# Reordering the input-projection slots of both layers: the value projection of the neighbourhood group moves ahead of the rotary query and key projections

A Trainium2 kernel in raw Bass, reviewed for correctness before it was run.

## The reference

~~~python
import jax
import jax.numpy as jnp
from jax import lax
import numpy as np
D_MODEL = 1024
BATCH = 1
SEQ = 512
DEPTH = 2
GRID_W = 64
CTX_LEN = 256
HEAD_DIM = 64
N_GROUPS = 4
GROUP_WIDTH = D_MODEL // N_GROUPS
MIX_WIDTH = N_GROUPS * GROUP_WIDTH
N_HEADS = GROUP_WIDTH // HEAD_DIM
N_KV_HEADS = N_HEADS // 2
KV_WIDTH = N_KV_HEADS * HEAD_DIM
WIN = 128
BLOCK = 128
NA_ROWS = 8
NA_COLS = 16
HGRN_CHUNK = 64
D_FF = 256 * ((8 * D_MODEL // 3 + 255) // 256)
CONV_W = 3
ROPE_BASE = 10000.0
ALPHA = (2 * DEPTH) ** 0.25
BETA = (8 * DEPTH) ** -0.25
EPS = 1e-6
IN_SPLIT = (GROUP_WIDTH, KV_WIDTH, KV_WIDTH,
            GROUP_WIDTH, KV_WIDTH, KV_WIDTH,
            GROUP_WIDTH, GROUP_WIDTH, GROUP_WIDTH, GROUP_WIDTH, GROUP_WIDTH,
            GROUP_WIDTH, GROUP_WIDTH, GROUP_WIDTH)
IN_WIDTH = sum(IN_SPLIT)
kernel_name = 'hybrid_parallel_groups_dit_block'
def _layer_norm(x, g, b):
    xf = x.astype(jnp.float32)
    mu = jnp.mean(xf, -1, keepdims=True)
    var = jnp.mean(jnp.square(xf - mu), -1, keepdims=True)
    return ((xf - mu) * lax.rsqrt(var + EPS) * g + b).astype(x.dtype)
def _rms_norm(x, g):
    xf = x.astype(jnp.float32)
    return (xf * lax.rsqrt(jnp.mean(jnp.square(xf), -1, keepdims=True) + EPS) * g).astype(x.dtype)
def _heads(a):
    return a.reshape(a.shape[0], a.shape[1], -1, HEAD_DIM)
def _split_cols(p):
    return jnp.split(p, np.cumsum(IN_SPLIT)[:-1].tolist(), axis=-1)
def _axial_rope_tables(n):
    t = jnp.arange(n)
    pos = jnp.stack([t // GRID_W, t % GRID_W], -1).astype(jnp.float32)
    n_freq = HEAD_DIM // 4
    inv = ROPE_BASE ** (-jnp.arange(n_freq, dtype=jnp.float32) / n_freq)
    ang = pos[:, :, None] * inv
    return jnp.cos(ang), jnp.sin(ang)
def _rope2d(x, cos, sin):
    B, S, H, D = x.shape
    xa = x.reshape(B, S, H, 2, 2, D // 4)
    x1, x2 = xa[..., 0, :], xa[..., 1, :]
    cs, sn = cos[:, None], sin[:, None]
    out = jnp.stack([x1 * cs - x2 * sn, x2 * cs + x1 * sn], axis=-2)
    return out.reshape(B, S, H, D).astype(x.dtype)
def _dense_attn(q, k, v, sink=None):
    B, T, H, dh = q.shape
    kvh = k.shape[2]
    g = H // kvh
    n_k = k.shape[1]
    s = jnp.einsum('btkgd,bskd->bkgts', q.reshape(B, T, kvh, g, dh), k).astype(jnp.float32) * dh ** -0.5
    if sink is not None:
        s = jnp.concatenate([s, jnp.broadcast_to(sink.astype(jnp.float32).reshape(1, kvh, g, 1, 1), (B, kvh, g, T, 1))], -1)
    p = jax.nn.softmax(s, -1)[..., :n_k].astype(v.dtype)
    return jnp.einsum('bkgts,bskd->btkgd', p, v).reshape(B, T, H * dh)
def _window_attn_latent(q, k, v, k_ctx, v_ctx, sink):
    B, S, H, dh = q.shape
    kvh = k.shape[2]
    g = H // kvh
    nb = S // BLOCK
    n_ctx = k_ctx.shape[1]
    qb = q.reshape(B, nb, BLOCK, kvh, g, dh)
    def band(a):
        ap = jnp.pad(a, ((0, 0), (WIN, WIN), (0, 0), (0, 0))).reshape(B, nb + 2, BLOCK, kvh, dh)
        return jnp.concatenate([ap[:, :-2], ap[:, 1:-1], ap[:, 2:]], axis=2)
    kb, vb = band(k), band(v)
    qpos = jnp.arange(nb)[:, None] * BLOCK + jnp.arange(BLOCK)[None]
    kpos = jnp.arange(nb)[:, None] * BLOCK - WIN + jnp.arange(3 * BLOCK)[None]
    kp = kpos[:, None, :]
    valid = (jnp.abs(qpos[:, :, None] - kp) <= WIN) & (kp >= 0) & (kp < S)
    scale = dh ** -0.5
    s_loc = jnp.einsum('bnqkgd,bnjkd->bkgnqj', qb, kb).astype(jnp.float32) * scale
    s_loc = jnp.where(valid, s_loc, -jnp.inf)
    s_ctx = jnp.einsum('bnqkgd,bckd->bkgnqc', qb, k_ctx).astype(jnp.float32) * scale
    s_sink = jnp.broadcast_to(sink.astype(jnp.float32).reshape(1, kvh, g, 1, 1, 1), (B, kvh, g, nb, BLOCK, 1))
    p = jax.nn.softmax(jnp.concatenate([s_loc, s_ctx, s_sink], -1), axis=-1).astype(v.dtype)
    n_loc = 3 * BLOCK
    o = (jnp.einsum('bkgnqj,bnjkd->bnqkgd', p[..., :n_loc], vb)
         + jnp.einsum('bkgnqc,bckd->bnqkgd', p[..., n_loc:n_loc + n_ctx], v_ctx))
    return o.reshape(B, S, H * dh)
def _global_attn_latent(q, k, v, k_ctx, v_ctx):
    B, S, H, dh = q.shape
    kvh = k.shape[2]
    g = H // kvh
    nb = S // BLOCK
    qb = q.reshape(B, nb, BLOCK, kvh, g, dh).transpose(1, 0, 2, 3, 4, 5)
    k_all = jnp.concatenate([k, k_ctx], 1)
    v_all = jnp.concatenate([v, v_ctx], 1)
    scale = dh ** -0.5
    def one_block(q_blk):
        s = jnp.einsum('bqkgd,bskd->bkgqs', q_blk, k_all).astype(jnp.float32) * scale
        p = jax.nn.softmax(s, -1).astype(v_all.dtype)
        return jnp.einsum('bkgqs,bskd->bqkgd', p, v_all)
    o = lax.map(one_block, qb)
    return o.transpose(1, 0, 2, 3, 4, 5).reshape(B, S, H * dh)
def _neigh_attn_latent(q, k, v, k_ctx, v_ctx, rpb):
    B, S, H, dh = q.shape
    rows = S // GRID_W
    kr = min(NA_ROWS, rows)
    qg = q.reshape(B, rows, GRID_W, H, dh)
    kg = k.reshape(B, rows, GRID_W, H, dh)
    vg = v.reshape(B, rows, GRID_W, H, dh)
    r = jnp.arange(rows)
    r0 = jnp.clip(r - kr // 2, 0, rows - kr)
    row_idx = r0[:, None] + jnp.arange(kr)[None]
    k_nb = kg[:, row_idx]
    v_nb = vg[:, row_idx]
    col = jnp.arange(GRID_W)
    c0 = jnp.clip(col - NA_COLS // 2, 0, GRID_W - NA_COLS)
    col_ok = (col[None] >= c0[:, None]) & (col[None] < c0[:, None] + NA_COLS)
    roff = row_idx - r[:, None] + (NA_ROWS - 1)
    coff = jnp.clip(col[None] - col[:, None], -(NA_COLS - 1), NA_COLS - 1) + (NA_COLS - 1)
    bias = rpb[:, roff[:, None, :, None], coff[None, :, None, :]]
    scale = dh ** -0.5
    s_loc = jnp.einsum('brqhd,brjchd->bhrqjc', qg, k_nb).astype(jnp.float32) * scale + bias.astype(jnp.float32)
    s_loc = jnp.where(col_ok[:, None, :], s_loc, -jnp.inf).reshape(B, H, rows, GRID_W, kr * GRID_W)
    s_ctx = jnp.einsum('brqhd,bthd->bhrqt', qg, k_ctx).astype(jnp.float32) * scale
    p = jax.nn.softmax(jnp.concatenate([s_loc, s_ctx], -1), axis=-1).astype(v.dtype)
    n_loc = kr * GRID_W
    p_loc = p[..., :n_loc].reshape(B, H, rows, GRID_W, kr, GRID_W)
    o = (jnp.einsum('bhrqjc,brjchd->brqhd', p_loc, v_nb)
         + jnp.einsum('bhrqt,bthd->brqhd', p[..., n_loc:], v_ctx))
    return o.reshape(B, S, H * dh)
def _hgrn_scan(q, k, v, logf, s0, with_output):
    B, T, H, DK = q.shape
    DV = v.shape[-1]
    L = HGRN_CHUNK
    n = T // L
    tril = jnp.tril(jnp.ones((L, L), dtype=bool))[None, :, :, None, None]
    def chunks(a):
        return a.reshape(B, n, L, H, a.shape[-1]).swapaxes(0, 1)
    def step(s, inp):
        qc, kc, vc, gc = inp
        b = jnp.cumsum(gc, axis=1)
        b_last = b[:, -1]
        s_new = jnp.exp(b_last)[..., None] * s + jnp.einsum('blhk,blhv->bhkv', kc * jnp.exp(b_last[:, None] - b), vc)
        if not with_output:
            return s_new, None
        o_inter = jnp.einsum('blhk,bhkv->blhv', qc * jnp.exp(b), s)
        diff = b[:, :, None] - b[:, None, :]
        dec = jnp.where(tril, jnp.exp(jnp.where(tril, diff, 0.0)), 0.0)
        a = jnp.sum(qc[:, :, None] * kc[:, None, :] * dec, axis=-1)
        o_intra = jnp.einsum('btsh,bshv->bthv', a, vc)
        return s_new, o_inter + o_intra
    s_fin, o = lax.scan(step, s0, (chunks(q), chunks(k), chunks(v), chunks(logf)))
    if with_output:
        o = o.swapaxes(0, 1).reshape(B, T, H, DV)
    return s_fin, o
def _hgrn_mixer(xs, cs, lb, onorm, need_ctx):
    q_x, i_x, zf_fx, zf_bx, g_x = xs
    q_c, i_c, zf_fc, zf_bc, g_c = cs
    B = q_x.shape[0]
    f32 = jnp.float32
    qh_x, ih_x = _heads(jax.nn.silu(q_x.astype(f32))), _heads(i_x.astype(f32))
    qh_c, ih_c = _heads(jax.nn.silu(q_c.astype(f32))), _heads(i_c.astype(f32))
    def gates(zf, lbd):
        f = lbd + (1.0 - lbd) * jax.nn.sigmoid(zf.astype(f32))
        return _heads(1.0 - f), _heads(jnp.log(f))
    outs_x, outs_c = [], []
    for d, (zf_x, zf_c) in enumerate(((zf_fx, zf_fc), (zf_bx, zf_bc))):
        k_x, lf_x = gates(zf_x, lb[d])
        k_c, lf_c = gates(zf_c, lb[d])
        lat = (qh_x, k_x, ih_x, lf_x)
        con = (qh_c, k_c, ih_c, lf_c)
        if d == 1:
            lat = tuple(a[:, ::-1] for a in lat)
            con = tuple(a[:, ::-1] for a in con)
        s0 = jnp.zeros((B, N_HEADS, HEAD_DIM, HEAD_DIM), f32)
        s_ctx, o_ctx = _hgrn_scan(*con, s0, need_ctx)
        _, o_lat = _hgrn_scan(*lat, s_ctx, True)
        if d == 1:
            o_lat = o_lat[:, ::-1]
            if need_ctx:
                o_ctx = o_ctx[:, ::-1]
        outs_x.append(o_lat)
        outs_c.append(o_ctx)
    def readout(o, gate):
        y = _rms_norm(o, onorm.reshape(N_HEADS, HEAD_DIM).astype(f32))
        y = y.reshape(o.shape[0], o.shape[1], GROUP_WIDTH) * jax.nn.silu(gate.astype(f32))
        return y.astype(gate.dtype)
    out_x = readout(outs_x[0] + outs_x[1], g_x)
    out_c = readout(outs_c[0] + outs_c[1], g_c) if need_ctx else None
    return out_x, out_c
def _token_mixers(px, pc, cos, sin, sink, qk_gain, lb, onorm, rpb, need_ctx):
    (qa, ka, va, qb, kb, vb, qc, ic, fcf, fcb, gc, qd, kd, vd) = _split_cols(px)
    (qa_c, ka_c, va_c, qb_c, kb_c, vb_c, qc_c, ic_c, fcf_c, fcb_c, gc_c, qd_c, kd_c, vd_c) = _split_cols(pc)
    ka_c, va_c = _heads(ka_c), _heads(va_c)
    o_a = _window_attn_latent(_rope2d(_heads(qa), cos, sin), _rope2d(_heads(ka), cos, sin), _heads(va), ka_c, va_c, sink)
    nq = lambda a: _rms_norm(_heads(a), qk_gain[0])
    nk = lambda a: _rms_norm(_heads(a), qk_gain[1])
    kb_c, vb_c = nk(kb_c), _heads(vb_c)
    o_b = _global_attn_latent(_rope2d(nq(qb), cos, sin), _rope2d(nk(kb), cos, sin), _heads(vb), kb_c, vb_c)
    o_c, oc_ctx = _hgrn_mixer((qc, ic, fcf, fcb, gc), (qc_c, ic_c, fcf_c, fcb_c, gc_c), lb, onorm, need_ctx)
    kd_c, vd_c = _heads(kd_c), _heads(vd_c)
    o_d = _neigh_attn_latent(_heads(qd), _heads(kd), _heads(vd), kd_c, vd_c, rpb)
    mix_x = jnp.concatenate([o_a, o_b, o_c, o_d], -1)
    mix_c = None
    if need_ctx:
        mix_c = jnp.concatenate([
            _dense_attn(_heads(qa_c), ka_c, va_c, sink),
            _dense_attn(nq(qb_c), kb_c, vb_c),
            oc_ctx,
            _dense_attn(_heads(qd_c), kd_c, vd_c)], -1)
    return mix_x, mix_c
def _conv_ffn(h, w_up, conv_w, conv_b, w_down):
    u = h @ w_up
    up = jnp.pad(u, ((0, 0), (1, 1), (0, 0)))
    u = up[:, :-2] * conv_w[0] + up[:, 1:-1] * conv_w[1] + up[:, 2:] * conv_w[2] + conv_b
    a, v = jnp.split(u, 2, axis=-1)
    return (jax.nn.silu(a) * v) @ w_down
def setup_inputs(seed: int = 0) -> dict:
    key = jax.random.key(seed)
    ks = jax.random.split(key, 19)
    f32 = jnp.float32
    nrm = lambda k, shape, s: jax.random.normal(k, shape, f32) * s
    return {
        'x': nrm(ks[0], (BATCH, SEQ, D_MODEL), 1.0),
        'c': nrm(ks[1], (BATCH, D_MODEL), 1.0),
        'ctx': nrm(ks[2], (BATCH, CTX_LEN, D_MODEL), 1.0),
        'c_ctx': nrm(ks[3], (D_MODEL,), 1.0),
        'w_mod': nrm(ks[4], (DEPTH, D_MODEL, 6 * D_MODEL), 0.5 * D_MODEL ** -0.5),
        'b_mod': nrm(ks[5], (DEPTH, 6 * D_MODEL), 0.02),
        'w_in': nrm(ks[6], (DEPTH, D_MODEL, IN_WIDTH), D_MODEL ** -0.5),
        'w_out': nrm(ks[7], (DEPTH, MIX_WIDTH, D_MODEL), BETA * MIX_WIDTH ** -0.5),
        'ln_g': 1.0 + nrm(ks[8], (DEPTH, 2, D_MODEL), 0.02),
        'ln_b': nrm(ks[9], (DEPTH, 2, D_MODEL), 0.02),
        'attn_sink': nrm(ks[10], (DEPTH, N_HEADS), 1.0),
        'qk_norm': 1.0 + nrm(ks[11], (DEPTH, 2, HEAD_DIM), 0.02),
        'hgrn_lb_logits': nrm(ks[12], (2, DEPTH, GROUP_WIDTH), 1.0),
        'hgrn_onorm': 1.0 + nrm(ks[13], (DEPTH, GROUP_WIDTH), 0.02),
        'na_rpb': nrm(ks[14], (DEPTH, N_HEADS, 2 * NA_ROWS - 1, 2 * NA_COLS - 1), 0.1),
        'ffn_w_up': nrm(ks[15], (DEPTH, D_MODEL, 2 * D_FF), D_MODEL ** -0.5),
        'ffn_conv_w': nrm(ks[16], (DEPTH, CONV_W, 2 * D_FF), CONV_W ** -0.5),
        'ffn_conv_b': nrm(ks[17], (DEPTH, 2 * D_FF), 0.02),
        'ffn_w_down': nrm(ks[18], (DEPTH, D_FF, D_MODEL), BETA * D_FF ** -0.5),
    }
def reference(x, c, ctx, c_ctx, w_mod, b_mod, w_in, w_out, ln_g, ln_b, attn_sink, qk_norm,
              hgrn_lb_logits, hgrn_onorm, na_rpb, ffn_w_up, ffn_conv_w, ffn_conv_b, ffn_w_down):
    cos, sin = _axial_rope_tables(x.shape[1])
    p_lb = jax.nn.softmax(hgrn_lb_logits.astype(jnp.float32), axis=1)
    lb_all = jnp.cumsum(p_lb, axis=1) - p_lb[:, :1]
    s_c = jax.nn.silu(c)
    s_cc = jax.nn.silu(c_ctx)
    h_x, h_c = x, ctx
    for l in range(DEPTH):
        need_ctx = l < DEPTH - 1
        mod_x = (s_c @ w_mod[l] + b_mod[l])[:, None, :]
        mod_c = s_cc @ w_mod[l] + b_mod[l]
        sa_x, ca_x, ga_x, sf_x, cf_x, gf_x = jnp.split(mod_x, 6, axis=-1)
        sa_c, ca_c, ga_c, sf_c, cf_c, gf_c = jnp.split(mod_c, 6, axis=-1)
        px = (h_x * (1.0 + ca_x) + sa_x) @ w_in[l]
        pc = (h_c * (1.0 + ca_c) + sa_c) @ w_in[l]
        mix_x, mix_c = _token_mixers(px, pc, cos, sin, attn_sink[l], qk_norm[l], lb_all[:, l],
                                     hgrn_onorm[l], na_rpb[l], need_ctx)
        h_x = _layer_norm(ALPHA * h_x + ga_x * (mix_x @ w_out[l]), ln_g[l, 0], ln_b[l, 0])
        f_x = _conv_ffn(h_x * (1.0 + cf_x) + sf_x, ffn_w_up[l], ffn_conv_w[l], ffn_conv_b[l], ffn_w_down[l])
        h_x = _layer_norm(ALPHA * h_x + gf_x * f_x, ln_g[l, 1], ln_b[l, 1])
        if need_ctx:
            h_c = _layer_norm(ALPHA * h_c + ga_c * (mix_c @ w_out[l]), ln_g[l, 0], ln_b[l, 0])
            f_c = _conv_ffn(h_c * (1.0 + cf_c) + sf_c, ffn_w_up[l], ffn_conv_w[l], ffn_conv_b[l], ffn_w_down[l])
            h_c = _layer_norm(ALPHA * h_c + gf_c * f_c, ln_g[l, 1], ln_b[l, 1])
    return h_x
_drawn_inputs = setup_inputs
def setup_inputs(seed=0):
    import zlib
    import numpy as np
    out = dict(_drawn_inputs(seed))
    spreads = {}
    factors = {'ctx': 6.257,
     'c_ctx': 2.754,
     'b_mod': 5.721,
     'attn_sink': 64.0,
     'qk_norm': 8.0,
     'hgrn_lb_logits': 8.0,
     'hgrn_onorm': 47.695,
     'na_rpb': 64.0,
     'ffn_conv_b': 8.0}
    for name, (base, spread) in spreads.items():
        noise = np.random.default_rng([zlib.crc32(name.encode()), seed]).standard_normal(out[name].shape)
        drawn = base * np.exp(spread * noise) if base else spread * noise
        out[name] = jnp.asarray(drawn.astype(out[name].dtype))
    for name, factor in factors.items():
        out[name] = (out[name] * factor).astype(out[name].dtype)
    return out
~~~

## The kernel before

This version passed the check below.

Parts that the change does not touch are left out, as marked.

~~~python
import concourse.bass as bass
from concourse import mybir
from contextlib import ExitStack
import math
D_MODEL, SEQ, CTX, DEPTH = 1024, 512, 256, 2
P = 128
KT = D_MODEL // P
TOK = SEQ + CTX
NLT, NCT = SEQ // P, CTX // P
NT = NLT + NCT
HEADS, HD = 4, 64
D_FF = 256 * ((8 * D_MODEL // 3 + 255) // 256)
FT = D_FF // P
ALPHA = (2 * DEPTH) ** 0.25
EPS = 1e-6
SCALE = HD ** -0.5
NEG = -1e30
LEVELS = 7
GRID_W, NA_ROWS, NA_COLS = 64, 8, 16
BIAS_ROWS = 2 * NA_ROWS - 2
SLOT = 2048
RING = 3
ACT_LEVELS = 3
SECOND_BEHIND = 4
COARSE = 2
KDN = 4
DN_GROUPS = -(-FT // KDN)
QA, KVA, QB, KVB, QC, IC, FCF, FCB, GC, QD, KD, VD = range(12)
FEATURE = (QC, FCF, FCB, QD, KD)
LATENT_ONLY = (QA, QB, QC, GC, QD)
MOD_FIRST = 8
MOD_ORDER = (0, 4, 1, 5, 2, 6, 3, 7)
ENTRANCE = 2
EARLY = 5
def slot_parts(l, s):
    ctx = l + 1 < DEPTH or s not in LATENT_ONLY
    if s in (FCF, FCB):
        return [("feat", b, w) for w in (1, 0) for b in range(2)]
    if s in FEATURE:
        return [("feat", b, w) for w in range(1 + ctx) for b in range(2)]
    return [("tok", p, 0) for p in range(2 + ctx)]
ORDERS = ((QC, GC, IC, QB, KVB, FCF, FCB, QA, KVA, VD, QD, KD),
          (QC, GC, IC, FCF, FCB, QB, QA, KVB, KVA, VD, QD, KD))
PIECES = 4
UNITS = 4 * NT
def mixer_jobs(l):
    whole = lambda s: [(("in", l, s, 0), p) for p in slot_parts(l, s)]
    order = ORDERS[l]
    gate = order.index(FCF)
    own = [p for s in order[:gate] for p in whole(s)]
    if l == 0:
        own = own[:2] + own[4:6] + own[2:4] + own[6:]
    forget = whole(FCF)
    extra = [(("mod", n // 24, n % 24, 0), ("mod", n, 0)) for n in range(MOD_FIRST, 24 + EARLY)] if l == 0 else []
    mixed, n = own[:1], len(own) - 1
    for k, part in enumerate(own[1:]):
        mixed += [part] + extra[k * len(extra) // n:(k + 1) * len(extra) // n]
    if gate == 3:
        mixed += forget[:2]
        early, flow = forget[2:], [p for s in order[gate + 1:] for p in whole(s)]
    else:
        mixed += forget
        early, flow = whole(FCB), [p for s in order[gate + 2:] for p in whole(s)]
    span = lambda p: 5.8 if p[0] == "tok" else 2.9 if p[2] else 5.45
    total = sum(span(p) for _, p in flow)
    jobs, at = [], 0.0
    for i, (key, part) in enumerate(early):
        jobs.append((key, part, [2 * i // len(early) - 2] * PIECES))
    for key, part in flow:
        steps = [at + span(part) * q / PIECES for q in range(PIECES)]
        jobs.append((key, part, [int(t / total * (UNITS + 1)) for t in steps]))
        at += span(part)
    return mixed, jobs
def weight_splits(l):
    own, jobs = mixer_jobs(l)
    order = ORDERS[l]
    begin = {}
    for key, _, at in jobs:
        begin.setdefault(order.index(key[2]), at[0])
    behind, late = {}, {}
    starts = [n for n, (key, _) in enumerate(own) if key[0] == "in"]
    own_slots = sorted({order.index(own[n][0][2]) for n in starts})
    jobs_at = [[n for n in starts if own[n][0][2] == order[at]] for at in own_slots]
    for at in own_slots:
        opening = max(jobs_at[at][0], jobs_at[at - 1][-1]) if at else 1 if l else -1
        behind[opening] = at + 1
    for at in range(own_slots[-1] + 2, len(order)):
        b, need = begin[at - 1], begin[at]
        for q in range(PIECES):
            i = b + 2 if order[at] == QD else b + 1 + (q // 2 if need >= b + 3 else 0)
            late.setdefault(i, []).append((at, q))
    return behind, late
def mods_behind(j):
    return int(0 < j <= 24 - EARLY)
def uses():
    u = [("mod", 0, i, 0) for i in MOD_ORDER]
    u.insert(MOD_FIRST // 2, ("in", 0, ORDERS[0][0], 0))
    for l in range(DEPTH):
        own, beside = mixer_jobs(l)
        behind, late = weight_splits(l)
        if -1 in behind:
            u.append(("in", l, ORDERS[l][behind[-1]], 0))
        for n, (key, _) in enumerate(own):
            u.append(key)
            if n in behind:
                u.append(("in", l, ORDERS[l][behind[n]], 0))
        for i in range(-2, UNITS + 1):
            u += [("in", l, ORDERS[l][at], 0) for at, _ in late.get(i, [])]
            u += [key for key, _, at in beside if i in at]
        u += [("out", l, n, g) for n in range(2) for g in range(KT // KDN)]
        nxt = list(range(EARLY, 24)) if l + 1 < DEPTH else []
        for j in range(FT):
            u.append(("up", l, j, 0))
            for _ in range(mods_behind(j)):
                if nxt:
                    u.append(("mod", l + 1, nxt.pop(0), 0))
        assert not nxt
        u += [("down", l, n, g) for n in range(2) for g in range(DN_GROUPS)]
    return u
USES = uses()
STREAM = list(dict.fromkeys(USES))
SLOT_AT = {key: n for n, key in enumerate(STREAM)}
def ring_plan():
    final = {key: n for n, key in enumerate(USES)}
    places = RING + 1 + ENTRANCE
    holder, count, plan = [None] * places, [0] * places, []
    for n, key in enumerate(STREAM):
        kind, l = key[:2]
        first = kind == "mod" and (l == 0 or key[2] < EARLY)
        inner = kind in ("up", "down") or l > 0 and (kind == "mod" and not first or key == ("in", l, QC, 0))
        free = range(1 if inner else 0, RING + 1 if first else RING)
        if kind == "mod" and l == 0 and key[2] < MOD_FIRST:
            free = range(places - 1, 0, -1)
        place = min(free, key=lambda p: -1 if holder[p] is None else final[STREAM[holder[p]]])
        count[place] += 1
        plan.append((place, count[place], holder[place]))
        holder[place] = n
    return plan
PLAN = ring_plan()
ENTRY = 2 * TOK + 2 * 512
def hybrid_backbone(nc, weights, x, ctx_in, consts, masks, params, bias_d, ln_rows, kept, out):
    f32, u8 = mybir.dt.float32, mybir.dt.uint8
    f32r = mybir.dt.float32r
    ALU, ACT, AX = mybir.AluOpType, mybir.ActivationFunctionType, mybir.AxisListType.X
    stack = ExitStack()
    starts = {}
    def sb(name, cols, dt=f32):
        starts[name] = -(-nc.sbuf_base // 32) * 32
        return stack.enter_context(nc.sbuf_tensor(name, [P, cols], dt))
    def sem(name):
        return stack.enter_context(nc.semaphore(name))
    with stack:
        H = sb("H", NT * D_MODEL)
        X = sb("X", KT * TOK)
        U = sb("U", 21504)
        W = sb("W", 9984)
        WR = sb("WR", RING * SLOT)
        CN = sb("CN", 1024)
        MK = sb("MK", 2 * LEVELS * 64, u8)
        PR = sb("PR", 1312)
        MOD = sb("MOD", DEPTH * 96)
        SC = sb("SC", 104)
        ST = sb("ST", 4 * 32 + 64 + 64)
        PS = [stack.enter_context(nc.psum_tensor(f"PS{i}", [P, 1024], f32)) for i in range(4)]
        XH = nc.alloc_sbuf_tensor_at("XH", [P, KT * TOK], f32r, offset=starts["X"])
        XL = nc.alloc_sbuf_tensor_at("XL", [P, KT * TOK], f32r, offset=starts["U"] + 4 * FT * TOK)
        EU = nc.alloc_sbuf_tensor_at("EU", [P, 21504], f32r, offset=starts["U"])
        EV = nc.alloc_sbuf_tensor_at("EV", [P, 2 * TOK], f32r, offset=starts["W"] + 4 * 1536)
        EW = nc.alloc_sbuf_tensor_at("EW", [P, 2 * ENTRY], f32r, offset=starts["W"] + 4 * 6656)
        WS = nc.alloc_sbuf_tensor_at("WS", [P, 2 * SLOT], f32r, offset=starts["W"] + 4 * 7680)
        HL = nc.alloc_sbuf_tensor_at("HL", [P, NT * D_MODEL], f32r, offset=starts["H"])
        WL = nc.alloc_sbuf_tensor_at("WL", [P, RING * SLOT], f32r, offset=starts["WR"])
        def bank(n, cols=512):
            return PS[n // 2][:, (n % 2) * 512:(n % 2) * 512 + cols]
        h3 = H[:, :].rearrange("p (t d) -> p t d", t=NT)
        x3 = X[:, :].rearrange("p (k t) -> p k t", k=KT)
        xh3 = XH[:, :].rearrange("p (k t) -> p k t", k=KT)
        xl3 = XL[:, :].rearrange("p (k t) -> p k t", k=KT)
        whole = lambda e: (e[:, 0:2 * TOK], e[:, 2 * TOK:ENTRY])
        entries = ([whole(EU[:, a:a + ENTRY]) for a in [e * ENTRY for e in (2, 3, 0, 1, 4)] + [FT * TOK]]
                   + [(EV[:, :], EU[:, 12800:13824]), (EU[:, 19456:20992], EU[:, 13824:14848])],
                   [whole(t[:, e * ENTRY:(e + 1) * ENTRY]) for t in (XH, XL, EW) for e in range(2)])
        ws5 = WS[:, :].rearrange("p (b s k c) -> p b s k c", b=2, s=2, k=KT)
        def uview(at, blocks, cols):
            return U[:, at:at + blocks * cols].rearrange("p (b c) -> p b c", b=blocks)
        cq, ci = uview(0, 2, TOK), uview(1536, NT, 256)
        cz = [uview(4608, 2, TOK), uview(3072, 2, TOK)]
        cg = uview(6144, NT, 256)
        qT = {"A": uview(7680, 2, TOK), "B": uview(11520, 2, TOK), "D": uview(15360, 2, TOK)}
        kT = {"A": uview(9216, 1, TOK), "B": uview(13056, 1, TOK), "D": uview(16896, 2, TOK)}
        vv = {"A": uview(10752, NT, 128), "B": uview(14592, NT, 128), "D": uview(19968, NT, 256)}
        biasv = U[:, 0:HEADS * BIAS_ROWS * 64].rearrange("p (h e) -> p h e", h=HEADS)
        g3 = uview(0, FT, TOK)
        ident = CN[:, 0:128]
        cosv = CN[:, 128:384].rearrange("p (t d) -> p t d", t=NLT)
        sinv = CN[:, 384:640].rearrange("p (t d) -> p t d", t=NLT)
        amask = CN[:, 640:1024]
        mk4 = MK[:, :].rearrange("p (d m t) -> p d m t", d=2, m=LEVELS)
        cvec = PR[:, 0:16]
        bmod = PR[:, 16:112].rearrange("p (l j) -> p l j", l=DEPTH)
        convp = PR[:, 112:464].rearrange("p (l w j) -> p l w j", l=DEPTH, w=4)
        lbl = PR[:, 464:472].rearrange("p (l e) -> p l e", l=DEPTH)
        qkn = PR[:, 472:728].rearrange("p (l w d) -> p l w d", l=DEPTH, w=2)
        onorm = PR[:, 728:1240].rearrange("p (l c) -> p l c", l=DEPTH)
        sinkv = PR[:, 1240:1248].rearrange("p (l h) -> p l h", l=DEPTH)
        scv = SC[:, 0:16].rearrange("p (k v) -> p k v", k=KT)
        lb4 = SC[:, 16:24].rearrange("p (l e) -> p l e", l=DEPTH)
        oml4 = SC[:, 24:32].rearrange("p (l e) -> p l e", l=DEPTH)
        lbt = SC[:, 32:48].rearrange("p (a e) -> p a e", a=4)
        cexp = SC[:, 48:64]
        sel = SC[:, 96:98]
        ones = SC[:, 98:99]
        pick = SC[:, 99:101]
        zcol = SC[:, 101:102]
        mhalf = SC[:, 64:64 + 32]
        mod3 = MOD[:, :].rearrange("p (l j v) -> p l j v", l=DEPTH, j=48)
        xlat = HL[:, 0:KT * SEQ].rearrange("p (k t) -> p k t", k=KT)
        xctx = HL[:, KT * SEQ:].rearrange("p (k t) -> p k t", k=KT)
        vlat = U[:, 7680:7680 + KT * SEQ].rearrange("p (k t) -> p k t", k=KT)
        vctx = U[:, 11776:11776 + KT * CTX].rearrange("p (k t) -> p k t", k=KT)
        lnp_mixer = x3[:, :, SEQ:TOK]
        places = [WR[:, r * SLOT:(r + 1) * SLOT] for r in range(RING)] + [U[:, at:at + SLOT] for at in (3072, 0, 5120)]
        pair = lambda e, at: e[:, at:at + 512].rearrange("p (c n) -> p c n", c=2)
        def high_piece(l, at, q):
            if l > 0 and at == 0:
                return pair(EU, 3072 + 512 * q)
            if ORDERS[l][at] == QD:
                return pair(EU, 17408 + 512 * q)
            if ORDERS[l][at] == KD:
                if q == 3:
                    return EU[:, 10496:10496 + 2 * 3840].rearrange("p (c n) -> p c n", c=2)[:, :, 0:256]
                return pair(EU, (19456, 9984, 13824)[q])
            if at % 2:
                return pair(EU, 15360 + 512 * q)
            return pair(EU, (19968, 20480, 20992, 17408)[q])
        def raw_piece(t, l, at, q):
            place = PLAN[SLOT_AT["in", l, ORDERS[l][at], 0]][0]
            return pair(t, place * SLOT + 512 * q)
        raw = U[:, 18432:19968].rearrange("p (r c) -> p r c", r=3)
        rot = [U[:, 9984:10496], U[:, 13824:14336]]
        rb = [U[:, 10496:10752], U[:, 14336:14592]]
        rss = ST[:, 220:236]
        maccs = [W[:, a:a + 1024].rearrange("p (r v c) -> p r v c", r=2, v=2) for a in (5120, 6144)]
# ... lines 244 to 246 left out
        EX = [W[:, i * 1152:(i + 1) * 1152].rearrange("p (e t) -> p e t", e=9) for i in range(2)]
        QE = [W[:, 2304 + i * 1024:2304 + (i + 1) * 1024] for i in range(2)]
        QL = [q[:, P:].rearrange("p (m t) -> p m t", m=LEVELS) for q in QE]
        KE = [W[:, 4352 + i * 1024:4352 + (i + 1) * 1024].rearrange("p (e t) -> p e t", e=8) for i in range(2)]
        YB = [W[:, 6400 + i * 256:6400 + (i + 1) * 256] for i in range(2)]
        QK = [W[:, 6912 + i * 128:6912 + (i + 1) * 128] for i in range(4)]
        KB = [W[:, 7424 + i * 128:7424 + (i + 1) * 128] for i in range(4)]
        CB = [W[:, 7936 + i * 128:7936 + (i + 1) * 128] for i in range(2)]
        AT = [[W[:, 8192 + (2 * d + i) * 256:8192 + (2 * d + i + 1) * 256].rearrange("p (h t) -> p h t", h=2)
               for i in range(2)] for d in range(2)]
        SS = W[:, 9216:9728].rearrange("p (d b v) -> p d b v", d=2, b=2)
        KDT = [W[:, 9728 + i * 128:9728 + (i + 1) * 128] for i in range(2)]
        osq = W[:, 6656:8192]
        PB = [W[:, i * 1536:(i + 1) * 1536] for i in range(2)]
        PT = [W[:, 3072 + i * 1536:3072 + (i + 1) * 1536] for i in range(2)]
        RB = [W[:, 6144 + i * 256:6144 + (i + 1) * 256] for i in range(2)]
# ... lines 263 to 272 left out
        DEC = ST[:, 216:220]
# ... lines 274 to 387 left out
        for l in range(DEPTH):
            own, late = mixer_jobs(l)
            for key, part, units_at in [(key, part, None) for key, part in own] + late:
# ... lines 391 to 393 left out
                j.kind, j.a, j.b = part
                j.rope = j.kind == "tok" and j.slot in (QA, KVA, QB, KVB)
                jobs.append(j)
        n_act = n_rope = n_e = 0
        n_dve = MOD_FIRST
        for j in jobs:
# ... lines 400 to 404 left out
            if j.rope:
                j.r = n_rope
                n_rope += 1
            j.is_e = j.slot in (FCF, FCB) and j.kind == "feat"
            if j.is_e:
                n_e += 1
# ... lines 411 to 485 left out
        SCAN_OUT = 11
# ... lines 487 to 596 left out
        for j in jobs:
            if j.kind != "mod":
                j.order = ORDERS[j.l].index(j.slot)
                first_job.setdefault((j.l, j.order), j)
                last_sum[j.l, j.order] = j.sum
        def pieces_to(l, at, q):
            return PIECES * (len(ORDERS[0]) * l + at) + q + 1
        POOL_K = 3
        def split_parts(q, nt):
# ... lines 606 to 664 left out
        def _(pe):
# ... lines 666 to 804 left out
            def project(l, j, piece):
# ... lines 806 to 826 left out
                for q in j.turns:
# ... lines 828 to 831 left out
                    r3 = rot[q.r % 2].rearrange("p (i c) -> p i c", i=2)
                    if q.slot in (QA, QB):
                        for g in range(2):
                            for i in range(2):
# ... lines 836 to 1108 left out
        def _(act):
# ... lines 1110 to 1126 left out
            def high_weights(l, at, q):
                place, count, _ = PLAN[SLOT_AT["in", l, ORDERS[l][at], 0]]
                if q == 0:
                    act.wait_ge(w_arrived[place], 16 * count)
                    if at >= 2:
                        act.wait_ge(job_sum, last_sum[l, at - 2])
                    elif l > 0 and at == 1:
                        act.wait_ge(acc_sum, 2 * tiles_before[2 * l])
                    if ORDERS[l][at] == QD:
                        act.wait_ge(roped, rope_end(l) - 1)
                    if ORDERS[l][at] == KD:
                        act.wait_ge(roped, rope_end(l))
                        act.wait_ge(rot_tp, rope_end(l))
# ... lines 1140 to 1181 left out
            def take_projections(l, js):
                dest = {QC: lambda a: cq[:, a, :], FCF: lambda a: cz[0][:, a, :], FCB: lambda a: cz[1][:, a, :],
                        QD: lambda a: qT["D"][:, a, :], KD: lambda a: kT["D"][:, a, :]}
                tok_dest = {IC: ci, GC: cg, VD: vv["D"]}
                for n_j, j in enumerate(js):
                    if j.kind == "mod":
                        copy_mod(MOD_FIRST + j.mac - 1)
                    else:
                        act.wait_ge(job_sum, j.sum)
                        ps3 = bank(j.bank).rearrange("p (i c) -> p i c", i=2)
                        if j.kind == "feat":
                            lo, hi = (0, SEQ) if j.b == 0 else (SEQ, TOK)
                            func, sc = {QC: (ACT.Silu, 1.0), FCF: (ACT.Exp, -1.0), FCB: (ACT.Exp, -1.0)}.get(
                                j.slot, (ACT.Copy, 1.0))
                            ins = act.activation(dest[j.slot](j.a)[:, lo:hi], bank(j.bank)[:, 0:hi - lo], func, scale=sc)
                        elif j.rope:
                            if j.slot in (KVA, KVB):
                                v = vv["A" if j.slot == KVA else "B"]
                                act.activation(v[:, 2 * j.a:2 * j.a + 2, :], ps3[:, :, P:], ACT.Copy)
                            if j.r >= 3:
                                act.wait_ge(roped, j.r - 2)
                            ins = act.activation(raw_of(j), bank(j.bank), ACT.Copy)
                        else:
                            ins = act.activation(tok_dest[j.slot][:, 2 * j.a:2 * j.a + 2, :], ps3,
                                                 ACT.Silu if j.slot == GC else ACT.Copy)
                        ins.then_inc(job_act, 1)
                    if js is own_of[l]:
# ... lines 1209 to 1214 left out
                    for q in j.turns:
                        act.wait_ge(rot_tp, q.r + 1)
                        grp = "A" if q.slot in (QA, KVA) else "B"
                        tb = bank(7)
                        cols = slice(q.a * 256, q.a * 256 + 256)
                        if q.slot in (QA, QB):
                            ins = act.activation(qT[grp][:, :, cols], tb.rearrange("p (g t) -> p g t", g=2), ACT.Copy)
                        else:
# ... lines 1223 to 1433 left out
        def _(dve):
# ... lines 1435 to 1566 left out
            def square_heads(j):
                if j.slot not in (QB, KVB):
                    return
                heads = 4 if j.slot == QB else 2
                dve.wait_ge(job_act, j.after[0])
                if j.r >= 1:
# ... lines 1573 to 1589 left out
            def rotate(j):
                l, heads = j.l, 4 if j.slot in (QA, QB) else 2
                rw = raw_of(j)
                ro = rot[j.r % 2]
# ... lines 1594 to 1599 left out
                rb3 = [w.rearrange("p (h d) -> p h d", d=HD)[:, 0:heads, :] for w in rb]
                if j.slot in (QB, KVB):
                    rs[0] += 1
                    dve.wait_ge(root_ready, rs[0])
                    for i in range(2):
# ... lines 1605 to 1607 left out
                        mark(ins) if i == 0 else step(ins)
                    gain = qkn[:, l, 0 if j.slot == QB else 1, :].unsqueeze(1).broadcast_to([P, heads, HD])
                    plain = j.a * 2 >= NLT
                    dst = ro.rearrange("p (i h d) -> p i h d", i=2, d=HD)[:, :, 0:heads, :] if plain else src4
# ... lines 1612 to 1643 left out
            def project(l):
# ... lines 1645 to 1649 left out
                for j in own_of[l]:
# ... lines 1651 to 1659 left out
                    if j.rope:
                        square_heads(j)
                        pending.append(j)
                    if j.slot == GC:
                        dve.wait_ge(job_act, j.after[0])
                        for i in range(2):
# ... lines 1666 to 1668 left out
            def forget(j):
                lo, hi = (0, SEQ) if j.b == 0 else (SEQ, TOK)
                d = 0 if j.slot == FCF else 1
                z = cz[d][:, j.a, lo:hi]
                e = 2 * d + j.a
# ... lines 1674 to 1994 left out
        def _(pool):
# ... lines 1996 to 2002 left out
            def head_roots(js):
                for j in js:
                    if j.rope and j.slot in (QB, KVB):
                        heads = 4 if j.slot == QB else 2
                        pool.wait_ge(ss_ready, roots[0] + 1)
                        for i in range(2):
# ... lines 2009 to 2179 left out
def kernel(x, c, ctx, c_ctx, w_mod, b_mod, w_in, w_out, ln_g, ln_b, attn_sink, qk_norm, hgrn_lb_logits,
# ... lines 2181 to 2184 left out
    A = np.asarray
# ... lines 2186 to 2190 left out
    for n, (kind, l, i, g) in enumerate(STREAM):
        if kind == "up":
            w = w_up[l].reshape(KT, P, 2, FT, P)[:, :, :, i, :].transpose(1, 0, 2, 3)
        elif kind in ("mod", "in"):
            w = (w_mod if kind == "mod" else w_in)[l][:, i * 256:(i + 1) * 256].reshape(KT, P, 256).transpose(1, 0, 2)
            if kind == "in" and i in (QA, QB):
                w = w.reshape(P, KT, 2, 2, HD).transpose(0, 1, 3, 2, 4)
        else:
# ... lines 2199 to 2224 left out
    aps = [nc.dram_tensor(f"in_{k}", v.shape, mybir.dt.from_np(v.dtype), kind="ExternalInput").ap()
           for k, v in arrays.items()]
    out = nc.dram_tensor("out_h", (SEQ, D_MODEL), mybir.dt.float32, kind="ExternalOutput").ap()
    kept = nc.dram_tensor("kept", (SEQ, D_MODEL), mybir.dt.float32, kind="Internal").ap()
# ... lines 2229 to 2232 left out
~~~

## The change

The change rearranges `ORDERS`, the sequence in which the twelve column groups of `w_in` are projected. The neighbourhood value projection `VD`, which needs no rotation, moves directly behind the forget gates, and layer 1 also pairs each rotary query with its key and value slot. Job units, weight splits, the stream and the ring plan are all derived from `ORDERS`, so they are recomputed. The projected quantities and their destinations stay the same.

~~~diff
--- before.py
+++ after.py
@@ -38,10 +38,10 @@
         return [("feat", b, w) for w in (1, 0) for b in range(2)]
     if s in FEATURE:
         return [("feat", b, w) for w in range(1 + ctx) for b in range(2)]
     return [("tok", p, 0) for p in range(2 + ctx)]
-ORDERS = ((QC, GC, IC, QB, KVB, FCF, FCB, QA, KVA, VD, QD, KD),
-          (QC, GC, IC, FCF, FCB, QB, QA, KVB, KVA, VD, QD, KD))
+ORDERS = ((QC, GC, IC, QB, KVB, FCF, FCB, VD, QA, KVA, QD, KD),
+          (QC, GC, IC, FCF, FCB, VD, QB, KVB, QA, KVA, QD, KD))
 PIECES = 4
 UNITS = 4 * NT
 def mixer_jobs(l):
     whole = lambda s: [(("in", l, s, 0), p) for p in slot_parts(l, s)]
~~~

## The check

The check is the build for the chip, then a run in the instruction-level simulator with its race detector on. The run must end, and the outputs must be finite and agree with the reference within bounds. The ways it can end:

A. it passes
B. a data race: two accesses to the same memory (SBUF, PSUM or DRAM) that nothing orders, a PSUM bank conflict among them
C. a semaphore race: a wait that different increments can meet, or an increment or clear that is not ordered with a wait and can change what the wait sees
D. deadlock or hang: instructions wait on each other for ever, whether the build finds the cycle, the simulator stops, or the run times out
E. NaN or inf turns up in an output or on the way
F. wrong values: finite, but they differ from the reference by more than the check allows
G. a read of memory that was never written or still holds another tile's data, or an access out of bounds
H. the build refuses the kernel: no space, an operand or instruction that the hardware rules do not allow, or a check of the builder such as low-precision accumulation
I. the chip stops the program with an error

## The review, before the run

The tables follow `ORDERS`, but the high-weight buffers and their waits were fitted to the old positions. The numbers below are for layer 0.

**Recomputed schedule.** `gate` is 5 and `early` is FCB. The flow is VD, QA, KVA, QD, KD, with spans 17.4, 17.4, 17.4, 16.7 and 16.7, so `total` is 85.6. Time maps to units by 25/85.6.
- VD parts: [0,0,0,1], [1,2,2,2], [3,3,4,4].
- QA begins at unit 5 and KVA at unit 10.
- KVA p1: [11,12,12,13]. KVA p2: [13,13,14,14].
- QD begins at unit 15 and KD at unit 20.

**QD's high weights: least trusted place.** `weight_splits` places QD with `i = b + 2`, where `b = begin[at - 1]`. The predecessor at position 9 used to be VD and is now KVA, so all four QD pieces fall at unit 10 + 2 = 12.

At q = 0, ACT executes `act.wait_ge(roped, rope_end(l) - 1)`. Layer 0 has 12 rope jobs, so this waits for 11, meaning KVA p1 (r = 10) must be rotated.
- KVA p1's last matmul piece is in unit 13.
- Its rotation needs ACT's own `act.activation(raw_of(j), bank(j.bank), ACT.Copy)` and the following `job_act` increment.
- ACT can issue that copy only after `act.wait_ge(job_sum, j.sum)`, so it stands later in ACT's in-order stream than the unit-12 wait.

ACT therefore waits for a count that depends on its own later instruction. No other engine's speed can resolve this.

In the old order KVA p2 finished at unit 9 and VD's three parts covered the gap, so the same wait at unit 12 was already met. Layer 1 has the same problem: KVA begins at 15, the QD split is at 17, and KVA p1's last piece is in unit 17.

**KD's high weights.** They fall at units 16 and 17 and wait for `rot_tp` to reach `rope_end(l)`. KVA p2 ends only at unit 14, and its transposes ride on later jobs through `j.turns`. VD no longer stands between to carry them, so this is a second tight place.

**Buffer overlap, earlier in time.** `high_piece` sends an ordinary even position to `(19968, 20480, 20992, 17408)`. The first three are exactly `vv["D"]`, columns 19968 to 21504. VD used to sit at 9, and only QD and KD followed, both with their own places. Now QA sits at even position 8 after VD at 7.
- QA's pieces are written at units 1,1,2,2. The waits there are only those for `w_arrived` and for `last_sum[l, at - 2]`, which is FCB.
- VD p1 and p2 are copied into 20480 and 20992 after units 2 and 4, over QA's high weights q = 1 and q = 2.
- In layer 1, QB at 6 does the same.

Values would be wrong even without the hang. It may also be a race: no visible line orders ACT's VD copy against the engine that reads the high piece to form the low part. Nor does one order VD p2's copy against PE reading QA q = 2 in unit 5. Scan semaphores in the omitted code may order them transitively. If they do not, the detector could stop the run before unit 12.

**Checked and safe.**
- `mixer_jobs` and `weight_splits` index without error. Layer 0's own slots remain 0 to 5 and layer 1's remain 0 to 3.
- `ring_plan`, `STREAM` and the host packing are rebuilt from the same tables.
- Columns 17408 to 17920 pass from position 8 to QD under `last_sum[l, 8]`.
- KVA's high pieces use 15360 to 17408 at units 6 and 7, after VD's sums and before QD or KD output.
- Shapes, dtypes and destinations do not change. All clobbering data is finite, so NaN is unlikely.

The circular wait on ACT is likely, from the visible lines. An earlier race report is the main alternative.

A 2%, B 36%, C 2%, D 49%, E 1%, F 7%, G 1%, H 2%, I 0%

Forecast: D

## The result

The version failed with a data race.

~~~text
RaceCondition: Single-core race (core 0)
WRITE(U) without proper synchronization with prior op READ(EU_51) which is Pool instruction #86, but this WRITE is only synchronized with Pool instructions through #85.
Prior Instruction I-22303 :  PL TensorTensor wait:S[in_high]>=33 out=[dt.float32r@WL_56_set+2048:[[6144, 128], [1, 512]]] in=[dt.float32@WR_set+2048:[[6144, 128], [1, 512]], dt.float32r@EU_51_set+19968:[[21504, 128], [1, 512]]] op=AluOpType.subtract  update:S[in_low]++1
Current Instruction I-13978 : ACT Activation wait:S[job_sum]>=25 out=[dt.float32@U_set+19968:[[21504, 128], [1, 512]]] in=[dt.float32@PS0_set:[[1024, 128], [1, 512]], 0, 1, 0] func=ActivationFunctionType.Copy  update:S[job_act]++1
~~~

## Why

The fault lies in the new `ORDERS`, taken together with staging addresses that did not move.

`high_piece` sends an ordinary even position to `pair(EU, (19968, 20480, 20992, 17408)[q])`. `EU` and `U` are two names for the same bytes, since `EU` is allocated at `starts["U"]`. `vv["D"]` is `uview(19968, NT, 256)`, so the first three even pieces are exactly the destination of `VD`. The scheme borrows columns of group D before they hold results. In the old order `VD` was at position 9 in both layers. After it came only `QD` and `KD`, which have places of their own. In the new order an even position follows `VD`: `QA` at 8 in layer 0, and `QB` at 6 and `QA` at 8 in layer 1.

The message can be counted out.

- **The Pool read.** It waits for `in_high` >= 33. By `pieces_to`, `4 * 8 + 0 + 1` is 33: layer 0, position 8, `q` 0, which is `QA`. Its raw operand at `WR` + 2048 is place 1, piece 0. Its `EU` operand at 19968 is the even address for `q` 0. It subtracts the high part from the raw weights to make the low part.
- **The ACT write.** It waits for `job_sum` >= 25. Layer 0 has 4 + 3 + 3 + 3 + 3 + 4 projection jobs in its own part and 4 for `FCB`, 24 in all, so the 25th is `VD` part 0. It writes 512 columns of `U` from 19968 with `Copy`, which is `vv["D"]` tiles 0 and 1.
- **The timing.** `VD` part 0 has its pieces in units 0, 0, 0 and 1. `QA`'s high pieces fall in units 1, 1, 2 and 2. The two meet in unit 1.

In the lines shown, the `VD` copy waits only for `job_sum`. That count says PE has finished `VD` part 0, which needs `VD`'s weights, not `QA`'s. The tool's "through #85" against #86 fits this: ACT learns of Pool's work before the read for `QA` but not of that read. This link is inferred, because PE's and Pool's waits are left out.

A wait by ACT on `in_low` before the copy would order these two instructions but would only silence this report. `QA`'s projection starts in unit 5. If PE multiplies by the high piece, as the split into high and low suggests, it would find `VD` results in place of the weights.

No repair is shown. The smallest one the evidence supports is to put `VD` back at position 9. Restoring both tuples gives the version that passed. Keeping layer 1's pairing as `QB, KVB, QA, KVA, VD, QD, KD` after `FCB` also puts `VD` at 9, but is not run. Position 8 would not do: the first of `VD`'s own high pieces would then lie where its part 0 lands. Keeping `VD` early needs another staging area for the even positions behind it, or another destination for `VD`, and no run shows that such space is free. The other staging addresses in `high_piece` did not cause this report.

The evidence does not settle whether the same version would also hang. In ACT's stream the `QD` wait for `roped`, at unit 12, seems to stand before ACT's copy of `KVA` part 1, whose last piece is in unit 13. `rope_end` and the unit loop are left out and the run stopped earlier. The collisions of `QA`'s other pieces and of layer 1 are likewise not run.

## On a chip

Yes, on the evidence of the code and the tool's report: ACT can overwrite the staged weights while Pool reads them, and even after a lucky read `QA`'s high part would hold `VD` results by the time its projection starts, if PE reads it from there (those lines are left out). The Trainium skill, page "Trainium Architecture — The Big Picture", says that the engines run in parallel and that unsynchronised access to the same memory is a real hazard. No run on a chip is shown.

## The review in hindsight

The review found the cause but chose another letter. Under "Buffer overlap, earlier in time" it named the even staging columns, `vv["D"]`, and the missing order between ACT's `VD` copy and the engine that forms the low part. It gave B 36% and forecast D.

The step that went wrong is the ranking. The review's own sentence, "If they do not, the detector could stop the run before unit 12.", was right: the overlap begins in unit 1 and the supposed hang in unit 12, so an unordered overlap comes first. The review let possible ordering through scan semaphores outweigh that. The visible `act.wait_ge(job_sum, j.sum)` for a `VD` job depends on `VD`'s weights and gives no order with Pool's read of `QA`'s piece. What the omitted lines might have added could not be known.

There is also a gap in the detail. "VD p1 and p2 are copied into 20480 and 20992 after units 2 and 4" leaves out part 0. The review's own tables put part 0's last piece and `QA`'s `q` 0 both in unit 1, at the same column 19968. That is the pair the tool reported.

The circular wait on `roped` was neither confirmed nor refuted.

## What to carry to other kernels

When a schedule table is reordered, list every buffer borrowed from a result that used to be written late, and check that nobody stages there, or still reads what was staged there, from the result's new time on. Check each part against each piece, the first included. A semaphore that reports a consumer's progress on one job does not by itself order reads made for the next job. When a data race and a hang are both in sight and the race comes first in execution order, forecast the race.
